# A change to a kernel

A Trainium2 kernel in raw Bass. Each change is traced through the code before it is run; then its result is given, and at the end why.

## The inputs

From the reference program:

~~~python
D_MODEL = 1024
BATCH = 1
SEQ = 256
DEPTH = 2
N_A_LAYERS = DEPTH // 2
N_B_LAYERS = DEPTH - N_A_LAYERS
PLE_DIM = 256
SSM_DIM = D_MODEL
SSM_GROUP_DIM = 16
SSM_GROUPS = SSM_DIM // SSM_GROUP_DIM
SSM_STATE = 64
SSM_CHUNK = 128
N_HEADS = 8
HEAD_DIM = 64
Q_BLOCK = 128
REL_BUCKETS = 32
REL_MAX_EXACT = REL_BUCKETS // 2
REL_MAX_DIST = 128
D_FF = 2816
CONV_WIDTH = 3
NEG_INF = -1e30
EPS = 1e-6
A_HEADS = 8
A_KV_HEADS = 2
A_WIDTH = A_HEADS * HEAD_DIM
A_KV_WIDTH = A_KV_HEADS * HEAD_DIM
IDX_HEADS = 4
IDX_DIM = 64
IDX_SCALE = (IDX_HEADS * IDX_DIM) ** -0.5
TOPK_MAX = 256
POOL_WINDOWS = (2, 4, 8, 16)
POOL_GROUP = 128
POOL_WIDTH = POOL_GROUP * len(POOL_WINDOWS)
EVEN_MIX_WIDTH = A_WIDTH + POOL_WIDTH
EVEN_IN_COLS = A_WIDTH + 2 * A_KV_WIDTH + IDX_HEADS * IDX_DIM + IDX_DIM + IDX_HEADS + POOL_WIDTH
C_HEADS = 16
C_WIDTH = C_HEADS * HEAD_DIM
D_FF_2 = -(-8 * D_MODEL // (3 * 256)) * 256
N_EVEN = (DEPTH + 1) // 2
N_ODD = DEPTH // 2
def setup_inputs(seed=0):
    out = dict(first_inputs(seed))
    for name, value in second_inputs(seed + 1).items():
        if name != "x":
            out[name + "_2"] = value
    return out
def setup_inputs(seed=0):
    import zlib
    import numpy as np
    out = dict(_drawn_inputs(seed))
    spreads = {}
    factors = {'ssm_norm': 3.835,
     'ssm_lambda_re': 8.0,
     'lambda_q1': 3.418,
     'lambda_k1': 4.62,
     'lambda_q2': 2.94,
     'lambda_k2': 4.326,
     'ple_norm': 3.691,
     'ev_q_norm_g_2': 8.0,
     'ev_k_norm_g_2': 8.0}
    for name, (base, spread) in spreads.items():
        noise = np.random.default_rng([zlib.crc32(name.encode()), seed]).standard_normal(out[name].shape)
        drawn = base * np.exp(spread * noise) if base else spread * noise
        out[name] = __import__('jax').numpy.asarray(drawn.astype(out[name].dtype))
    for name, factor in factors.items():
        out[name] = (out[name] * factor).astype(out[name].dtype)
    return out
~~~

## The kernel

This version passes the check below. Parts that the changes do not touch are left out, as marked.

~~~python
import math
from contextlib import ExitStack
import numpy as np
import concourse.bass as bass
from concourse import mybir
P = 128
D = 1024
T = 256
KT = D // P
TT = T // P
FF = 2816
STEPS = FF // (2 * P)
GROUPS, GDIM, STATE = 64, 16, 64
PAIRS = GROUPS // 2
HEADS, HD = 8, 64
SEL = 64
STICKS = 16
# ... lines 18 to 33 left out
UNITS = ["ssm", "s5", "ffn0", "ple0", "kv", "q", "diff", "ffn1", "ple1", "even", "mixed", "ffn2",
         "odd", "stick", "ffn3"]
UNIT = {n: i for i, n in enumerate(UNITS)}
SET = dict(ssm=2, s5=1, ffn0=0, ple0=0, kv=1, q=0, diff=1, ffn1=0, ple1=0, even=1, mixed=1,
# ... lines 38 to 50 left out
        self.sem, self.n, self.i, self.per = sem, 0, None, 0
# ... lines 52 to 58 left out
class Counts:
# ... lines 60 to 65 left out
    def up(self, ins, name):
        c = self.of(name)
        c.n += 1
        ins.then_inc(c.sem, 1)
    def up_and_wait(self, ins, name):
        self.up(ins, name)
        self.eng.wait_ge(self.of(name).sem, self.of(name).value())
    def tell(self, name):
        c = self.of(name)
        c.n += 1
        self.eng.sem_inc(c.sem, 1)
    def wait(self, name, k=1):
        c = self.of(name)
        c.n += k
        self.eng.wait_ge(c.sem, c.value())
# ... lines 81 to 87 left out
def program(nc, a, out):
# ... lines 89 to 91 left out
    with ctx:
        def sb(name, shape, dt=f32):
            return ctx.enter_context(nc.sbuf_tensor(name, shape, dt))
# ... lines 95 to 98 left out
        sq = sb("sq", [P, KT, T])
# ... lines 100 to 103 left out
        with nc.sbuf_tensor("mix_r", [P, MIX], f32r) as mix_r:
# ... lines 105 to 111 left out
        acc = ctx.enter_context(nc.psum_tensor("acc", [P, 4, 512], f32))
        up = [ctx.enter_context(nc.psum_tensor(f"up{i}", [P, 2, T], f32)) for i in range(2)]
        aux = [ctx.enter_context(nc.psum_tensor(f"aux{i}", [P, 512], f32)) for i in range(2)]
        eps, neg_lam, sub_g, lam_e = little[:, 0:1], little[:, 1:2], little[:, 2:3], little[:, 3:5]
# ... lines 116 to 122 left out
        def sem(name):
            if name not in sems:
                sems[name] = ctx.enter_context(nc.semaphore(name))
            return sems[name]
# ... lines 127 to 154 left out
        (d_k, d_q, d_v, d_bias, d_tmp, d_sq, d_l, d_a, d_at, d_st, d_half) = carve(
            (KT, T), (KT, T), (TT, D), (HEADS, T), (3, 2 * T), (2, 2 * T), (2, 2 * T), (2, T),
            (2, 2 * T), (64,), (P,))
        at = KT * T * 2 + TT * D + HEADS * T + 5 * 2 * T
        d_sq_r = mix_r[:, at:at + 4 * T].rearrange("p (a b) -> p a b", a=2)
        at += 2 * 2 * T + 2 * T + 2 * 2 * T + 64 + P
        d_half_r = mix_r[:, at:at + P]
        d_row = d_a.rearrange("p a b -> p (a b)")[0:HEADS, 0:384]
        d_oh = mix[0:33, 0:384 + HEADS]
        (e_v, e_k, e_q, e_pl, e_tmp, e_sq, e_l, e_a, e_at, e_mask, e_causal, e_w, e_rel, e_st, e_m8,
# ... lines 165 to 169 left out
        e_sq_r = mix_r[:, at:at + 4 * T].rearrange("p (a b) -> p a b", a=2)
        at += 2 * 2 * T
        e_half_r = mix_r[:, at:at + P]
        e_pb = e_tmp.rearrange("p a b -> p (a b)")[:, 0:4 * (16 + T)].rearrange("p (a b) -> p a b", a=4)
        (k_k, k_q, k_v, k_mask, k_tri, k_z, k_t, k_b, k_a, k_out) = carve(
# ... lines 175 to 182 left out
        def hi(name):
            return opnd[SET[name]][:, 0]
# ... lines 185 to 209 left out
        def _(pool):
# ... lines 211 to 226 left out
            for k, (f0, f1, op) in enumerate([(fr, fi, ALU.subtract), (fi, fr, ALU.add)]):
                c.up(nc.gpsimd.tensor_tensor(s_c[:, k], cr, f0, ALU.mult), "pool_step")
                c.up_and_wait(nc.gpsimd.tensor_tensor(s_cf, ci, f1, ALU.mult), "pool_step")
                c.up_and_wait(nc.gpsimd.tensor_tensor(s_c[:, k], s_c[:, k], s_cf, op), "s5_c_ready")
            def sums(n):
# ... lines 232 to 234 left out
                c.up(nc.gpsimd.tensor_tensor(m[:, :, 0], m[:, :, 0], r[:, :, 1], ALU.add), "s5_sum")
# ... lines 236 to 268 left out
            for g in range(4):
                wdt = 2 ** g
                c.up_and_wait(nc.gpsimd.tensor_tensor(dst[:, g:, 16:], src[:, g:, 16:], src[:, g:, 16 - wdt:16 + T - wdt],
                                                      ALU.add), "pool_step")
# ... lines 273 to 281 left out
        def _(act):
# ... lines 283 to 285 left out
            def high_part(s, i=None):
# ... lines 287 to 290 left out
                c.up(A(w_hi[:, s % SPLIT], ring[:, s % RING], ACT.Copy), "w_hi_ready")
# ... lines 292 to 295 left out
            def new_operand(name, squares=True):
                for m in range(KT):
                    if squares:
                        c.up(A(sq[:, m], x[:, m], ACT.Square), "sq_ready")
                    c.up(A(hi(name)[:, m], x[:, m], ACT.Copy, scale=gain(name, m)), "hi_ready")
            def from_psum(name, m, src, buf, scale=1.0):
# ... lines 302 to 304 left out
                c.up_and_wait(A(b, src, ACT.Copy, scale=scale), "act_step")
                c.up(A(hi(name)[:, m], b, ACT.Copy), "hi_ready")
            def rms(tokens=False):
                nc.scalar.preload_act_table_set("natural_log_exp_and_others")
                c.wait("ssq")
                c.up_and_wait(A(rstd[:], aux[1][:, 0:T], ACT.Ln, scale=1.0 / D, bias=eps), "act_step")
                c.up(A(rstd[:], rstd[:], ACT.Exp, scale=-0.5), "rstd")
                if tokens:
                    c.up_and_wait(A(tok[:, 2:4], aux[0][:, 0:2], ACT.Ln, scale=1.0 / D, bias=eps), "act_step")
                    c.up(A(tok[:, 2:4], tok[:, 2:4], ACT.Exp, scale=-0.5), "rstd_tok")
# ... lines 315 to 323 left out
            for m in range(KT):
                c.up(A(hi("ssm")[:, m], x[:, m], ACT.Copy, scale=gain("ssm", m)), "hi_ready")
            high_parts_to(1)
            for m in range(KT):
                c.up(A(sq[:, m], x[:, m], ACT.Square), "sq_ready")
# ... lines 329 to 334 left out
            c.up(A(w[:, 4], s_phi, ACT.Sin, scale=TWO_PI), "s5_sc")
            c.up(A(w[:, 5], s_phi, ACT.Sin, scale=TWO_PI / 2), "s5_sc")
            c.up(A(s_e[:, 2], w[:, 12], ACT.Sin, scale=TWO_PI), "s5_sc")
            c.up(A(w[:, 13], w[:, 12], ACT.Sin, scale=TWO_PI / 2), "s5_sc")
            def s5_tables(g):
                q = slice(8 * g, 8 * g + 8)
                c.wait("s5_frac")
                c.up_and_wait(A(s_cs[:, q], s_sn[:, q], ACT.Sin, scale=TWO_PI / 2), "s5_sin")
                c.up(A(s_sn[:, q], s_sn[:, q], ACT.Sin, scale=TWO_PI), "s5_sin")
# ... lines 344 to 349 left out
            def u_high(m):
                act.wait_ge(sem("up_free"), m // 2 + 1)
                c.up(A(hi("s5")[:, m], sq[:, m], ACT.Copy), "u_hi")
# ... lines 353 to 358 left out
            c.up(A(b_hi, s_b, ACT.Copy), "b_hi")
# ... lines 360 to 363 left out
            for m in range(KT):
# ... lines 365 to 368 left out
                c.up_and_wait(A(s_y[:, 1], s_y[:, 0], ACT.Gelu_apprx_tanh), "act_step")
                c.up(A(hi("s5")[:, m], s_y[:, 1], ACT.Copy), "hi_ready")
            def operand_tile(name, m):
                c.wait("x_ready")
                c.up(A(sq[:, m], x[:, m], ACT.Square), "sq_ready")
                c.up(A(hi(name)[:, m], x[:, m], ACT.Copy, scale=gain(name, m)), "hi_ready")
# ... lines 375 to 412 left out
            def pe_operand(l):
                act.wait_ge(dma[f"pe{l}"], 16)
                for k in range(2):
                    c.up(A(opnd[1][:, 0, 6 + k], f_pe[:, k], ACT.Copy), "pe_hi")
# ... lines 417 to 433 left out
            def head_norms(n, count, raw, sqb, sq_r, first, banks):
                if n < count:
                    if n >= 2:
                        act.wait_ge(sem("qk_ready"), first + n - 1)
                    c.wait("hn_raw")
                    c.up_and_wait(A(sqb[:, n % 2], raw[:, n % 3], ACT.Square), "act_step")
                    if n:
                        act.wait_ge(sem("hn_ssq"), first + n)
                    c.up(A(sq_r[:, 0], sqb[:, n % 2], ACT.Copy), "hn_sq")
                if 1 <= n <= count:
                    b = sqb[:, (n - 1) % 2]
# ... lines 445 to 447 left out
                    c.up_and_wait(A(b, banks[(n - 1) % 2], ACT.Ln, scale=1.0 / HD, bias=eps), "hn_ln")
                    c.up(A(b, b, ACT.Exp, scale=-0.5), "hn_rstd")
            def softmax_exp(n, lbuf, st):
                nk = P * (n % 2 + 1)
                c.wait("neg_max")
                b = n % 2
                for e in range(2):
                    L = lbuf[:, b].rearrange("p (c k) -> p c k", c=2)[:, e, 0:nk]
                    c.up(A(L, L, ACT.Exp, bias=st[:, 40 + 2 * b + e:41 + 2 * b + e],
                           accum_out=st[:, 44 + 2 * b + e:45 + 2 * b + e]), "exps")
            def attn_copy(n, at, per):
                nk = n % 2 + 1
                c.wait("at_ps")
                src = up[n % 2][:].rearrange("p a t -> p (a t)").rearrange("p (j k q) -> p j k q", j=per, k=4 // per)
                for j in range(per):
                    t = (n // 2) % 2
                    dst = at[:, per * t + j].rearrange("p (k q) -> p k q", k=2)[:, 0:nk, (n % 2) * P:(n % 2) * P + P]
                    c.up(A(dst, src[:, j, 0:nk], ACT.Copy), "at_sb")
            act.dma_start(f_pe[:, 0:2], a["p0"]).then_inc(dma["pe0"], 16)
            pe_operand(0)
            ffn(0, "ple0")
            ple(0, ["kv", "q"])
            S = START["kvq"]
            high_parts_to(S + 2)
            c.wait("mix_free")
            act.dma_start(d_oh, a["bias_oh"]).then_inc(dma["bias_oh"], 16)
            act.dma_start(d_half, a["halves"]).then_inc(dma["halves"], 16)
            rms(True)
            high_parts_to(S + 3)
            c.wait("bias_sb")
            act.dma_start(a["scratch"], d_row.unsqueeze(1).broadcast_to([HEADS, P, 384])).then_inc(dma["bias_w"], 16)
            act.wait_ge(dma["halves"], 16)
            c.up(A(d_half_r, d_half, ACT.Copy), "half_r")
            for n in range(8 + 1):
                high_parts_to(S + 4 + n + 2)
                if n == 4:
                    act.wait_ge(dma["bias_w"], 16)
# ... lines 485 to 508 stand in the diff
            ffn(1, "ple1")
            ple(1, ["even"])
            S = START["evin"]
            high_parts_to(S + 2)
            c.wait("mix_free")
            act.dma_start(e_half, a["halves"]).then_inc(dma["halves"], 16)
            act.dma_start(e_causal, a["causal"]).then_inc(dma["causal"], 16)
# ... lines 516 to 533 stand in the diff
                    from_psum("mixed", h, aux[h % 2][:, 0:T], e_out)
            for m in range(4):
                c.wait("pool_ps")
                from_psum("mixed", 4 + m, acc[:, m, 0:T], e_out, pcol("pscale", m, 1))
            residual("ffn2", START["evout"])
            ffn(2, "odd")
            S = START["qkv"]
            high_parts_to(S + 2)
            c.wait("mix_free")
            act.dma_start(k_mask, a["stickmask"]).then_inc(dma["stickmask"], 16)
            act.dma_start(k_tri, a["tri"]).then_inc(dma["stickmask"], 16)
            rms(True)
            for s in range(S, S + 12):
                high_parts_to(s + 2)
            high_parts_to(S + 14)
# ... lines 549 to 557 stand in the diff
                    h = n - 3
                    c.wait("log_a")
                    if h >= 2:
                        c.wait("stick_pv")
                    c.up(A(k_a[:, h % 2], k_z[:, h % 4], ACT.Exp), "a_sb")
                if n >= 6 and n % 2 == 0:
                    m = n // 2 - 3
                    act.wait_ge(sem("stick_pv"), 2 * m + 2)
                    from_psum("stick", m, aux[m % 2][:, 0:T], k_out)
            residual("ffn3", START["out"])
            ffn(3, None)
        @block.vector
        def _(dve):
            c = Counts(dve, sem)
            V = nc.vector
            def step(ins):
                c.up_and_wait(ins, "dve_step")
            def low_tile(name, m, squares=True):
                c.wait("hi_ready")
                c.up(V.scalar_tensor_tensor(lo(name)[:, m], x[:, m], gain(name, m), hi(name)[:, m].bitcast(f32),
                                            ALU.mult, ALU.subtract), "lo_ready")
                if squares:
                    add_square(m)
            def low_of(name, m, buf):
                c.wait("hi_ready")
                c.up(V.tensor_tensor(lo(name)[:, m], buf[:, m % 2], hi(name)[:, m].bitcast(f32), ALU.subtract),
                     "lo_ready")
            def add_square(m):
# ... lines 586 to 588 left out
                if m:
                    c.up(V.tensor_tensor(sq[:, 0], sq[:, 0], sq[:, m], ALU.add), "sq_sum")
            def over_rms(dst, u):
                c.up_and_wait(V.tensor_tensor(dst, up[u][:], rstd[:].unsqueeze(1).broadcast_to([P, 2, T]), ALU.mult),
# ... lines 593 to 596 left out
            def less_whole_turns(dst, src, tmp):
                step(V.tensor_scalar(tmp, src, ROUND, -ROUND, ALU.add, ALU.add))
                step(V.tensor_tensor(dst, src, tmp, ALU.subtract))
            dve.wait_ge(dma["s5_par"], 16)
            c.wait("dt")
            c.up_and_wait(V.tensor_tensor(w[:, 1], lr, w[:, 0], ALU.mult), "s5_mu")
# ... lines 603 to 607 left out
            c.tell("s5_turn")
            dve.wait_ge(dma["par"], 16)
            step(V.tensor_tensor(tok[:, 0:2], pcol("lam")[:, 0:2], pcol("lam")[:, 2:4], ALU.mult))
            c.up(V.tensor_scalar(sub_g, pcol("subln"), 1.0 - LAM_INIT, None, ALU.mult), "lam_prod")
            def s5_turns(g):
# ... lines 613 to 616 left out
                c.tell("s5_frac")
            def s5_cosines(g):
                q = slice(8 * g, 8 * g + 8)
                c.wait("s5_half")
                step(V.tensor_scalar(s_cs[:, q], s_cs[:, q], -2.0, 1.0, ALU.mult, ALU.add))
                c.tell("s5_tables")
            def s5_u_low(g):
                c.wait("u_hi", 2)
                q = slice(2 * g, 2 * g + 2)
                c.up(V.tensor_tensor(lo("s5")[:, q], sq[:, q], hi("s5")[:, q].bitcast(f32), ALU.subtract), "u_lo")
# ... lines 627 to 634 left out
            for h in (4, 2, 1):
                c.up_and_wait(V.tensor_tensor(sq[:, 0:h], sq[:, 0:h], sq[:, h:2 * h], ALU.add), "sq_sum")
# ... lines 637 to 639 left out
            step(V.tensor_scalar(neg_lam, neg_lam, -LAM_INIT, None, ALU.add))
            for s in range(4):
                if s == 0:
# ... lines 643 to 645 left out
                    step(V.tensor_scalar(w[:, 6], w[:, 6], -2.0, 1.0, ALU.mult, ALU.add))
                    step(V.tensor_tensor(w[:, 6], w[:, 6], s_mag, ALU.mult))
                    step(V.tensor_scalar(w[:, 6], w[:, 6], -1.0, None, ALU.add))
# ... lines 649 to 651 left out
                    step(V.tensor_tensor(w[:, 8], w[:, 8], w[:, 9], ALU.add))
# ... lines 653 to 655 left out
                    step(V.tensor_tensor(w[:, 9], w[:, 9], w[:, 10], ALU.add))
# ... lines 657 to 662 left out
                    step(V.tensor_scalar(s_e[:, 0], w[:, 13], -2.0, 1.0, ALU.mult, ALU.add))
                    step(V.tensor_scalar(s_e[:, 1], s_e[:, 2], -1.0, None, ALU.mult))
                    c.tell("s5_f")
# ... lines 666 to 670 left out
                over_rms(sq[:, 2 * s:2 * s + 2], s % 2)
# ... lines 672 to 680 left out
            def s5_products(n):
# ... lines 682 to 686 left out
                bu = acc[:, 2 * (n % 2):2 * (n % 2) + 2].rearrange("p e (k t) -> p e k t", t=P)
                c.up(V.tensor_tensor(by_chunk(s_m[:, n % 3]), local(s_cs, n, 4), bu, ALU.mult), "s5_prod")
                c.up(V.tensor_tensor(by_chunk(s_m[:, 3]), local(s_sn, n, 4), bu, ALU.mult), "s5_prod")
            def s5_scans(n):
                z = s_m[:, n % 3]
                def scans(chunk):
                    q = slice(chunk * P, chunk * P + P)
                    for e in range(2):
                        r = s_mag[:, 2 * n + e:2 * n + e + 1].broadcast_to([P, P])
                        for k in range(2):
                            ins = V.tensor_tensor_scan(z[:, e, k, q], r, z[:, e, k, q],
                                                       s_init[:, e, k:k + 1] if chunk else 0.0, ALU.mult, ALU.add)
# ... lines 699 to 705 left out
                c.up(V.tensor_tensor(s_init[:, :, 0], s_t[:, 0, :, 0], s_t[:, 1, :, 1], ALU.add), "dve_step")
                step(V.tensor_tensor(s_init[:, :, 1], s_t[:, 0, :, 1], s_t[:, 1, :, 0], ALU.add))
                scans(1)
                c.tell("s5_scan")
# ... lines 710 to 716 left out
            def s5_output(m):
                dve.wait_ge(sem("s5_y"), 2 * m + 2)
                c.up_and_wait(V.scalar_tensor_tensor(s_y[:, 0], sq[:, m], pcol("dskip", m, 1), aux[m % 2][:, 0:T],
                                                     ALU.mult, ALU.add), "s5_ysum")
            def s5_low(m):
                c.wait("hi_ready")
                c.up(V.tensor_tensor(lo("s5")[:, m], s_y[:, 1], hi("s5")[:, m].bitcast(f32), ALU.subtract), "lo_ready")
# ... lines 724 to 746 left out
            for m in range(KT):
                c.wait("gated")
                step(V.tensor_tensor(f_h[:, 0], up[m % 2][:, 0], f_gg[:, 0], ALU.mult))
                c.tell("up_free")
                c.up_and_wait(V.tensor_tensor(x[:, m], x[:, m], f_h[:, 0], ALU.add), "x_ready")
# ... lines 752 to 754 left out
            def ffn(l, end):
# ... lines 756 to 761 left out
                def tile(s, k, u, i, n, parity, part):
                    dve.wait_ge(sem("mm_done"), s + k + 1 if i is None else i * 6 + (s + k + 1))
                    us = f_u[:, 0:2, 2:258]
                    if conv:
                        over_rms(us, u)
                        for t in range(2):
# ... lines 768 to 774 left out
                            step(V.tensor_scalar(f_c[:, t], f_u[:, t, 2:258], w4[2], w4[3], ALU.mult, ALU.add))
                            step(V.scalar_tensor_tensor(f_c[:, t], f_u[:, t, 1:257], w4[1], f_c[:, t], ALU.mult, ALU.add))
                            ins = V.scalar_tensor_tensor(f_c[:, t], f_u[:, t, 0:256], w4[0], f_c[:, t], ALU.mult, ALU.add)
                            if t == 0:
                                c.up_and_wait(ins, "g_ready")
# ... lines 780 to 782 left out
                    else:
                        over_rms(us, u)
                        c.tell("g_ready")
# ... lines 786 to 790 left out
                    c.up_and_wait(V.tensor_tensor(hl, f_h[:, 0], hh.bitcast(f32), ALU.subtract), "h_ready")
# ... lines 792 to 803 left out
                for m in range(KT):
                    if m % 2 == 0:
                        c.wait("acc_bank") if m < KT - 2 else dve.wait_ge(sem("mm_done"), S + 33)
                    c.up_and_wait(V.tensor_tensor(x[:, m], x[:, m], acc[:, m // 2, (m % 2) * T:(m % 2) * T + T],
                                                  ALU.add), "x_ready")
# ... lines 809 to 817 left out
            def ple(l, ends):
                S = START[f"ple{l}"]
                u0 = BANK[f"ple{l}"]
                c.wait("rstd")
                for g in range(4):
                    b = 2 * (g % 2)
                    dve.wait_ge(sem("mm_done"), S + g + 2)
                    over_rms(f_u[:, b:b + 2, 2:258], (u0 + g) % 2)
                    c.tell("ple_u")
                    c.wait("gated")
                    step(V.tensor_tensor(f_c[:, b:b + 2], f_c[:, b:b + 2],
                                         acc[:, g].rearrange("p (a t) -> p a t", a=2), ALU.mult))
                    for e in range(2):
                        m = 2 * g + e
                        c.up_and_wait(V.tensor_tensor(x[:, m], x[:, m], f_c[:, b + e], ALU.add), "x_ready")
                        if m:
                            low_tile(ends[0], m - 1)
                low_tile(ends[0], KT - 1)
                c.tell("mix_free")
                for name in ends[1:]:
                    for m in range(KT):
                        low_tile(name, m, squares=False)
            def residual(name, S, u0):
                for g in range(4):
                    dve.wait_ge(sem("mm_done"), S + g + 1)
                    for e in range(2):
                        m = 2 * g + e
                        c.up_and_wait(V.tensor_tensor(x[:, m], x[:, m], up[(u0 + g) % 2][:, e], ALU.add), "x_ready")
                        if m:
                            low_tile(name, m - 1)
                    c.tell("up_free")
                low_tile(name, KT - 1)
            def values(s, u, dst, n):
# ... lines 851 to 862 stand in the diff
                nk = P * (n % 2 + 1)
                b = n % 2
                L = lbuf[:, b].rearrange("p (c k) -> p c k", c=2)[:, :, 0:nk]
                c.wait("scores")
                S2 = acc[:, 2 * b:2 * b + 2, 0:nk]
                c.up_and_wait(V.scalar_tensor_tensor(L, S2, HD ** -0.5, bias.unsqueeze(1).broadcast_to([P, 2, nk]),
                                                     ALU.mult, ALU.add), "scores_read")
                c.up(V.tensor_reduce(st[:, 40 + 2 * b:42 + 2 * b], L, AX.X, ALU.max, negate=True), "neg_max")
            def softmax_tail(n, lbuf, abuf, st, diff):
                nk = P * (n % 2 + 1)
                b = n % 2
                L = lbuf[:, b].rearrange("p (c k) -> p c k", c=2)[:, :, 0:nk]
                c.wait("exps", 2)
                if n >= 2:
                    c.wait("at_ps")
                r = st[:, 48 + 2 * b:50 + 2 * b]
                step(V.reciprocal(r, st[:, 44 + 2 * b:46 + 2 * b]))
                if diff:
                    step(V.tensor_tensor(r[:, 1:2], r[:, 1:2], neg_lam, ALU.mult))
                    step(V.tensor_scalar(L[:, 1], L[:, 1], r[:, 1:2], None, ALU.mult))
                    c.up(V.scalar_tensor_tensor(abuf[:, b, 0:nk], L[:, 0], r[:, 0:1], L[:, 1], ALU.mult, ALU.add),
                         "probs")
                else:
                    ab = abuf[:, b].rearrange("p (c k) -> p c k", c=2)
                    step(V.tensor_scalar(ab[:, 0, 0:nk], L[:, 0], r[:, 0:1], None, ALU.mult))
                    c.up(V.tensor_scalar(ab[:, 1, 0:nk], L[:, 1], r[:, 1:2], None, ALU.mult), "probs")
                dve.wait_ge(sem("probs"), c.of("probs").value())
            pe_operand()
            ffn(0, "ple0")
            ple(0, ["kv", "q"])
            S, u0 = START["kvq"], BANK["kvq"]
            c.wait("rstd_tok")
            for g in range(4):
                values(S + g, (u0 + g) % 2, d_v[:, :, g * 256:(g + 1) * 256], 256)
                c.tell("up_free")
                if g == 1:
                    c.wait("bias_ps")
                    c.up(V.tensor_copy(d_row, aux[0][0:HEADS, 0:384]), "bias_sb")
            c.wait("rstd")
            def diff_normed(n):
                c.wait("hn_rstd")
                dst = (d_k if n % 2 == 0 else d_q)[:, 2 * (n // 2):2 * (n // 2) + 2]
                c.up_and_wait(V.scalar_tensor_tensor(dst, d_tmp[:, n % 3].rearrange("p (a t) -> p a t", a=2),
                                                     pcol("qk", n % 2, 1),
                                                     d_sq[:, n % 2].rearrange("p (a t) -> p a t", a=2),
# ... lines 908 to 931 stand in the diff
                                                ALU.mult, ALU.subtract), "lo_ready")
            c.wait("at_ps", 2)
            residual("ffn1", START["wo"], BANK["wo"])
            pe_operand()
            ffn(1, "ple1")
            ple(1, ["even"])
            S, u0 = START["evin"], BANK["evin"]
            c.wait("rstd_tok")
            dve.wait_ge(sem("mm_done"), S + 1)
            for t in range(TT):
                step(V.tensor_scalar(e_v[:, t], up[u0 % 2][:, t, 0:P], tok[:, 2 + t:3 + t], None, ALU.mult))
                step(V.tensor_scalar(e_w[:, t], up[u0 % 2][:, t, P:P + 4], tok[:, 2 + t:3 + t], 1.0 / 16,
                                     ALU.mult, ALU.mult))
            c.tell("up_free")
            c.wait("rstd")
            def even_normed(n):
                c.wait("hn_rstd")
                src = e_tmp[:, n % 3].rearrange("p (a t) -> p a t", a=2)
                bc = e_sq[:, n % 2].rearrange("p (a t) -> p a t", a=2)
                if n == 0:
                    c.up_and_wait(V.scalar_tensor_tensor(e_k, src[:, 0], pcol("evqk", 0, 1), bc[:, 0],
                                                         ALU.mult, ALU.mult), "qk_ready")
                else:
                    c.up_and_wait(V.scalar_tensor_tensor(e_q[:, 2 * n - 2:2 * n], src, pcol("evqk", 1, 1), bc,
                                                         ALU.mult, ALU.mult), "qk_ready")
            def pooled_slot(g):
# ... lines 958 to 973 stand in the diff
                    step(V.max(e_m8, sc))
                    step(V.match_replace(sc, e_m8, sc, TAKEN))
                    if r in between:
                        between[r]()
# ... lines 978 to 994 stand in the diff
            for n in range(8 + 4):
                if n < 8:
                    softmax_head(n, e_l, e_st, e_mask[:, n % 2, 0:P * (n % 2 + 1)])
                if 1 <= n <= 8:
                    softmax_tail(n - 1, e_l, e_a, e_st, False)
                if n >= 7 and n % 2:
                    low_of("mixed", (n - 7) // 2, e_out)
            for m in range(3, KT):
                low_of("mixed", m, e_out)
            residual("ffn2", START["evout"], BANK["evout"])
            ffn(2, "odd")
            c.tell("mix_free")
            S, u0 = START["qkv"], BANK["qkv"]
            c.wait("rstd_tok")
            for g in range(4):
                values(S + g, (u0 + g) % 2, k_v[:, :, g * 256:(g + 1) * 256], 256)
                c.tell("up_free")
            c.wait("rstd")
            for n in range(8):
                dve.wait_ge(sem("mm_done"), S + 5 + n)
                dst = (k_k if n % 2 == 0 else k_q)[:, 2 * (n // 2):2 * (n // 2) + 2]
                over_rms(dst, (u0 + 4 + n) % 2)
                c.tell("stick_qk")
            dve.wait_ge(dma["stickmask"], 32)
            for n in range(STICKS + 3):
                if n < STICKS:
                    c.wait("z_ps")
                    if n >= 4:
                        c.wait("a_sb")
                    c.up(V.scalar_tensor_tensor(k_z[:, n % 4], acc[:, n % 2, 0:384], HD ** -0.5, k_mask,
                                                ALU.mult, ALU.add), "z_sb")
                if n >= 3:
                    h = n - 3
# ... lines 1028 to 1037 stand in the diff
                    low_of("stick", (n - 7) // 2, k_out)
            low_of("stick", 6, k_out)
            low_of("stick", 7, k_out)
            residual("ffn3", START["out"], BANK["out"])
            ffn(3, None)
        @block.tensor
        def _(pe):
            c = Counts(pe, sem)
            MM = nc.tensor.matmul
            used = [0]
            def slot_ready(s, i=None):
                pe.wait_ge(sem("w_ready"), s + 1 if i is None else i * 6 + (s + 1))
            def bank(i=None, loop_uses=0):
                u = used[0]
                used[0] += 1
                if u >= 2:
                    pe.wait_ge(sem("up_free"), u - 1 if i is None else i * 4 + (u - 1))
                return up[u % 2]
            def three(o, l_hi, l_lo, r_hi, r_lo, start, stop):
                MM(o, l_hi, r_hi, start=start, stop=False, skip_group_check=True)
                MM(o, l_lo, r_hi, start=False, stop=False, skip_group_check=True)
                return MM(o, l_hi, r_lo, start=False, stop=stop, skip_group_check=True)
            def up_slot(name, s, i=None, fresh=False, tiles=2):
# ... lines 1061 to 1063 left out
                for k in range(KT):
                    if fresh:
                        c.wait("hi_ready")
                        c.wait("lo_ready")
                    for m in range(tiles):
                        w = slice((2 * k + m) * P, (2 * k + m + 1) * P)
                        ins = three(o[:, m], w_hi[:, b, w], w_lo[:, b, w], hi(name)[:, k], lo(name)[:, k],
                                    k == 0 and m == 0, k == KT - 1)
                c.up(ins, "mm_done")
            def token_slot(name, s, fresh=False):
# ... lines 1074 to 1076 left out
                for k in range(KT):
                    if fresh:
                        c.wait("hi_ready")
                        c.wait("lo_ready")
                    for t in range(TT):
                        w = slice(2 * k * P, (2 * k + 2) * P)
                        q = slice(t * P, (t + 1) * P)
                        ins = three(o[:, t], hi(name)[:, k, q], lo(name)[:, k, q], w_hi[:, b, w], w_lo[:, b, w],
                                    k == 0 and t == 0, k == KT - 1)
                c.up(ins, "mm_done")
            def down_slot(s, ops, first, last, i=None, each=False, added=None):
                slot_ready(s, i)
                b = s % SPLIT
                for m in range(KT):
                    if added is not None and m % 2 == 0:
                        pe.wait_ge(sem("x_ready"), added + m + 2)
                    for k in range(2):
                        w = slice((8 * k + m) * P, (8 * k + m + 1) * P)
                        ins = three(acc[:, m // 2, (m % 2) * T:(m % 2) * T + T], w_hi[:, b, w], w_lo[:, b, w],
# ... lines 1096 to 1100 left out
            def rms(tokens=False, adds=KT - 1):
                c.wait("sq_sum", adds)
                ins = MM(aux[1][:, 0:T], ones, sq[:, 0], start=True, stop=True)
                if tokens:
                    for t in range(TT):
                        ins = MM(aux[0][:, t:t + 1], sq[:, 0, t * P:(t + 1) * P], ones[:, 0:1], start=True, stop=True)
# ... lines 1107 to 1118 left out
            def s5_in(n):
# ... lines 1120 to 1124 left out
                for e in range(2):
                    r = slice(32 * (2 * b + e), 32 * (2 * b + e) + 32)
                    for k in range(2):
                        ins = three(acc[:, 2 * b + e, k * T:(k + 1) * T], b_hi[r, k, m], b_lo[r, k, m],
                                    hi("s5")[r, m], lo("s5")[r, m], True, True)
# ... lines 1130 to 1194 left out
            def head_stats(n, sq_r, half_r, banks):
# ... lines 1196 to 1199 left out
                MM(banks[n % 2], half_r, sq_r[:, 0], start=True, stop=False, skip_group_check=True)
                c.up(MM(banks[n % 2], half_r, sq_r[:, 1], start=False, stop=True, skip_group_check=True), "hn_ssq")
            def transposes(n, abuf, per):
                nk = n % 2 + 1
# ... lines 1204 to 1206 left out
                for j in range(per):
                    for k in range(nk):
# ... lines 1209 to 1224 left out
            c.up(MM(aux[0][0:HEADS, 0:384], d_oh[:, 384:384 + HEADS], d_oh[:, 0:384], start=True, stop=True), "bias_ps")
            token_slot("kv", S + 2)
            token_slot("kv", S + 3)
            c.wait("hi_ready", 8)
            c.wait("lo_ready", 8)
            c.wait("half_r")
            for n in range(8 + 1):
                if n < 8:
                    up_slot("kv" if n % 2 == 0 else "q", S + 4 + n)
                if n >= 1:
                    head_stats(n - 1, d_sq_r, d_half_r, [acc[:, 0], acc[:, 1]])
            c.wait("hn_ln", 2)
            c.wait("qk_ready", 8)
            def diff_scores(n):
                h, qb = n // 2, n % 2
                if n >= 2:
                    c.wait("scores_read")
                for e in range(2):
                    r = slice(HD * e, HD * e + HD)
                    ins = MM(acc[:, 2 * (n % 2) + e, 0:P * (qb + 1)], d_q[r, h, qb * P:(qb + 1) * P],
                             d_k[r, h, 0:P * (qb + 1)], start=True, stop=True)
                c.up(ins, "scores")
            def diff_values(h):
                pe.wait_ge(sem("at_sb"), 2 * h + 2)
                if h >= 2:
# ... lines 1250 to 1266 stand in the diff
            assert used[0] == BANK["wo"]
            for g in range(4):
                up_slot("diff", S + g, fresh=(g == 0))
            ffn(1, "ffn1")
            ple(1)
            S = START["evin"]
            assert used[0] == BANK["evin"]
            token_slot("even", S, fresh=True)
            rms(True)
            banks = [aux[0][:], aux[1][:]]
            up_slot("even", S + 1)
            up_slot("even", S + 2)
# ... lines 1279 to 1285 stand in the diff
                             e_pl[r, 1 + h // 2, qb * P:(qb + 1) * P], e_pl[r, 0, 0:P * (qb + 1)],
                             start=True, stop=True)
                c.up(ins, "idx_ps")
            index_scores(0)
            up_slot("even", S + 3)
            index_scores(1)
            up_slot("even", S + 4)
            head_stats(1, e_sq_r, e_half_r, banks)
            up_slot("even", S + 5)
# ... lines 1295 to 1303 stand in the diff
                if n >= 2:
                    c.wait("scores_read")
                for e in range(2):
                    r = slice(HD * e, HD * e + HD)
                    ins = MM(acc[:, 2 * (n % 2) + e, 0:P * (qb + 1)], e_q[r, h, qb * P:(qb + 1) * P],
                             e_k[r, 0:P * (qb + 1)], start=True, stop=True)
                c.up(ins, "scores")
            at0 = 2 * HEADS
            for n in range(8 + 4):
                if n < 8:
                    even_scores(n)
                if 3 <= n < 11:
                    transposes(n - 3, e_a, 2)
                if n >= 5 and n % 2:
                    h = (n - 5) // 2
                    pe.wait_ge(sem("at_sb"), at0 + 4 * (h + 1))
                    if h >= 2:
                        pe.wait_ge(sem("hi_ready"), KT * UNIT["mixed"] + h - 1)
                    for e in range(2):
                        o = aux[h % 2][HD * e:HD * e + HD]
                        at = e_at[:, 2 * (h % 2) + e]
# ... lines 1325 to 1329 left out
                if n == 9:
                    c.wait("scores_read", 2)
                    c.wait("pooled")
                    for m in range(4):
                        c.up(MM(acc[:, m, 0:T], e_pw[:, m], e_cnt[:, m], start=True, stop=True), "pool_ps")
# ... lines 1335 to 1351 left out
            for n in range(STICKS + 4):
                if n < STICKS:
                    m, r = n // 2, slice(HD * (n % 2), HD * (n % 2) + HD)
                    if n >= 2:
                        c.wait("z_sb")
                    MM(acc[:, n % 2, 0:T], k_k[r, m, 0:P], k_q[r, m, 0:T], start=True, stop=True)
                    c.up(MM(acc[:, n % 2, T:T + P], k_k[r, m, P:T], k_q[r, m, P:T], start=True, stop=True), "z_ps")
                if 2 <= n < STICKS + 2:
# ... lines 1360 to 1363 left out
                    o, b = acc[:, 2 + h % 2], k_b[:, h % 2]
# ... lines 1365 to 1368 left out
                if n >= 4:
# ... lines 1370 to 1372 left out
                    if h % 2 == 0 and m >= 2:
                        pe.wait_ge(sem("hi_ready"), KT * UNIT["stick"] + m - 1)
# ... lines 1375 to 1443 left out
def _layout(i):
# ... lines 1445 to 1476 left out
    wb = np.concatenate([i["rel_bias"], np.full((1, HEADS), NEG, f)])
# ... lines 1478 to 1488 left out
def kernel(**inputs):
# ... lines 1490 to 1495 left out
    scratch = nc.dram_tensor("bias_rows", (HEADS * P * 384,), f32, kind="Internal").ap()
    a["scratch"] = scratch.rearrange("(h p m) -> h p m", h=HEADS, p=P)
    a["scratch_toeplitz"] = bass.AP(tensor=scratch.tensor, offset=P - 1, ap=[[383, P], [P * 384, HEADS], [1, T]])
# ... lines 1499 to 1502 left out
~~~

## The check

Each version is built for the chip and then run in the instruction-level simulator with its race detector on. The run must end, and the outputs must be finite and agree with the reference within bounds. A version can fail by a data race, a semaphore race, a deadlock, NaN or inf, wrong values, a read of memory that it has not written, or a refusal by the build. The simulator fills memory that was never written with NaN and refuses most reads of bytes that still belong to an earlier tile.

## Change 1, to the kernel above

~~~diff
--- before.py
+++ after.py
@@ -485,24 +485,24 @@
                     act.dma_start(d_bias, a["scratch_toeplitz"]).then_inc(dma["bias_r"], 16)
                 head_norms(n, 8, d_tmp, d_sq, d_sq_r, 0, [acc[:, 0], acc[:, 1]])
             high_parts_to(S + 14)
-            for n in range(2 * HEADS + 9):
-                if n < 2 * HEADS:
-                    softmax_exp(n, d_l, d_st)
-                if 3 <= n < 2 * HEADS + 3:
-                    attn_copy(n - 3, d_at, 1)
-                if n % 2 and 5 <= n < 2 * HEADS + 5:
-                    h = (n - 5) // 2
+            for n in range(2 * HEADS + 10):
+                if n % 2 and 7 <= n < 2 * HEADS + 7:
+                    h = (n - 7) // 2
                     c.wait("pv")
                     c.up(A(sq[:, h], aux[h % 2][:, 0:T], ACT.Copy), "o_raw")
                     c.up(A(d_q[:, h], aux[h % 2][:, 0:T], ACT.Square), "o_sq")
-                if n % 2 == 0 and 8 <= n < 2 * HEADS + 8:
-                    h = n // 2 - 4
+                if n % 2 and 9 <= n < 2 * HEADS + 9:
+                    h = (n - 9) // 2
                     c.wait("o_ssq")
                     c.up_and_wait(A(d_q[:, h], aux[h % 2][:, T:2 * T], ACT.Ln, scale=1.0 / P, bias=eps), "o_ln")
                     c.up(A(d_q[:, h], d_q[:, h], ACT.Exp, scale=-0.5), "o_rstd")
-                if n % 2 == 0 and n >= 10:
+                if n % 2 and n >= 11:
                     c.wait("o_norm")
-                    c.up(A(hi("diff")[:, n // 2 - 5], sq[:, n // 2 - 5], ACT.Copy, scale=sub_g), "hi_ready")
+                    c.up(A(hi("diff")[:, (n - 11) // 2], sq[:, (n - 11) // 2], ACT.Copy, scale=sub_g), "hi_ready")
+                if 3 <= n < 2 * HEADS + 3:
+                    attn_copy(n - 3, d_at, 1)
+                if n < 2 * HEADS:
+                    softmax_exp(n, d_l, d_st)
             residual("ffn1", START["wo"])
             act.dma_start(f_pe[:, 0:2], a["p1"]).then_inc(dma["pe1"], 16)
             pe_operand(1)
@@ -516,18 +516,23 @@
             act.dma_start(e_cnt, a["count"]).then_inc(dma["causal"], 16)
             act.dma_start(e_pw, a["pool_w"]).then_inc(dma["causal"], 16)
             rms(True)
+            e_relu = e_at.rearrange("p a b -> p (a b)").rearrange("p (q h k) -> p q h k", q=2, h=4)
             for n in range(3 + 1):
                 high_parts_to(S + (3, 5, 6, 8)[n])
+                if n in (1, 2):
+                    nk = P * n
+                    c.wait("idx_ps")
+                    c.up(A(e_relu[:, n - 1, :, 0:nk], acc[:, 0:4, 0:nk], ACT.Relu), "idx_relu")
                 if n == 0:
                     act.wait_ge(dma["halves"], 32)
                     c.up(A(e_half_r, e_half, ACT.Copy), "half_r")
                 head_norms(n, 3, e_tmp, e_sq, e_sq_r, 8, [aux[0][:], aux[1][:]])
             high_parts_to(S + 9)
             for n in range(8 + 5):
+                if 3 <= n < 11:
+                    attn_copy(n - 3, e_at, 2)
                 if n < 8:
                     softmax_exp(n, e_l, e_st)
-                if 3 <= n < 11:
-                    attn_copy(n - 3, e_at, 2)
                 if n >= 6 and n % 2 == 0:
                     c.wait("pv")
                     h = n // 2 - 3
@@ -549,9 +554,8 @@
             nc.scalar.preload_act_table_set("natural_log_exp_and_others")
             for n in range(STICKS + 5):
                 if n < STICKS:
-                    c.wait("z_sb")
+                    c.wait("z_abs")
                     t = k_t[:, n % 2]
-                    c.up_and_wait(A(t, k_z[:, n % 4], ACT.Abs), "act_step")
                     c.up_and_wait(A(t, t, ACT.Exp, scale=-1.0), "act_step")
                     c.up(A(t, t, ACT.Ln, bias=1.0), "log1p")
                 if 3 <= n < STICKS + 3:
@@ -851,12 +855,11 @@
                 dve.wait_ge(sem("mm_done"), s + 1)
                 for t in range(TT):
                     step(V.tensor_scalar(dst[:, t], up[u][:, t, 0:n], tok[:, 2 + t:3 + t], None, ALU.mult))
-            def head_raw(n, s, u, tmp, sqb, sq_r, normed=None):
+            def head_raw(n, s, u, tmp):
                 dve.wait_ge(sem("mm_done"), s + 1)
                 over_rms(tmp[:, n % 3].rearrange("p (a t) -> p a t", a=2), u)
                 c.tell("hn_raw")
-                if normed and n >= 2:
-                    normed(n - 2)
+            def head_low(n, sqb, sq_r):
                 c.wait("hn_sq")
                 c.up(V.tensor_tensor(sq_r[:, 1], sqb[:, n % 2], sq_r[:, 0].bitcast(f32), ALU.subtract), "hn_lo")
             def softmax_head(n, lbuf, st, bias):
@@ -908,24 +911,26 @@
                                                      ALU.mult, ALU.mult), "qk_ready")
             for n in range(8 + 2):
                 if n < 8:
-                    head_raw(n, S + 4 + n, (u0 + 4 + n) % 2, d_tmp, d_sq, d_sq_r, diff_normed)
-                else:
+                    head_raw(n, S + 4 + n, (u0 + 4 + n) % 2, d_tmp)
+                if n >= 2:
                     diff_normed(n - 2)
+                if n < 8:
+                    head_low(n, d_sq, d_sq_r)
             dve.wait_ge(dma["bias_r"], 16)
-            for n in range(2 * HEADS + 9):
+            for n in range(2 * HEADS + 10):
                 if n < 2 * HEADS:
                     h = n // 2
                     bias = d_bias[:, h, 0:T] if n % 2 else d_bias[:, h, P:T]
                     softmax_head(n, d_l, d_st, bias)
                 if 1 <= n <= 2 * HEADS:
                     softmax_tail(n - 1, d_l, d_a, d_st, True)
-                if n % 2 and n >= 9:
-                    h = (n - 9) // 2
+                if n % 2 == 0 and 10 <= n < 2 * HEADS + 10:
+                    h = (n - 10) // 2
                     c.wait("o_raw")
                     c.wait("o_rstd")
                     c.up(V.tensor_tensor(sq[:, h], sq[:, h], d_q[:, h], ALU.mult), "o_norm")
-                if n % 2 == 0 and n >= 10:
-                    h = n // 2 - 5
+                if n % 2 and n >= 11:
+                    h = (n - 11) // 2
                     dve.wait_ge(sem("o_norm"), h + 1)
                     c.wait("hi_ready")
                     c.up(V.scalar_tensor_tensor(lo("diff")[:, h], sq[:, h], sub_g, hi("diff")[:, h].bitcast(f32),
@@ -958,16 +963,14 @@
                 dve.wait_ge(sem("mm_done"), S + 6 + g)
                 over_rms(e_u[:, 2 * g:2 * g + 2, 16:], (u0 + 5 + g) % 2)
                 c.tell("pool_in")
+            e_relu = e_at.rearrange("p a b -> p (a b)").rearrange("p (q h k) -> p q h k", q=2, h=4)
             def index(qb, between):
                 nk = P * (qb + 1)
                 sc = e_mask[:, qb, 0:nk]
-                c.wait("idx_ps")
-                step(V.tensor_copy(sc, e_causal[:, qb, 0:nk]))
+                c.wait("idx_relu")
                 for h in range(4):
-                    rel = acc[:, h, 0:nk]
-                    step(V.tensor_scalar(e_rel[:, 0:nk], rel, 0.0, e_w[:, qb, h:h + 1], ALU.max, ALU.mult))
-                    step(V.tensor_tensor(sc, sc, e_rel[:, 0:nk], ALU.add))
-                c.tell("idx_read")
+                    step(V.scalar_tensor_tensor(sc, e_relu[:, qb, h, 0:nk], e_w[:, qb, h:h + 1],
+                                                sc if h else e_causal[:, qb, 0:nk], ALU.mult, ALU.add))
                 if -1 in between:
                     between[-1]()
                 for r in range(SEL // 8):
@@ -978,17 +981,21 @@
                 step(V.tensor_scalar(sc, sc, TAKEN / 2, NEG, ALU.is_gt, ALU.mult))
                 step(V.tensor_tensor(sc, sc, e_causal[:, qb, 0:nk], ALU.add))
             def raw(n, s):
-                head_raw(n, S + s, (u0 + s) % 2, e_tmp, e_sq, e_sq_r)
+                head_raw(n, S + s, (u0 + s) % 2, e_tmp)
+            def low(n):
+                head_low(n, e_sq, e_sq_r)
             raw(0, 1)
             step(V.tensor_copy(e_pl[:, 0], e_tmp[:, 0, T:2 * T]))
+            low(0)
             for b in (e_u, e_pa):
                 step(V.memset(b[:, :, 0:16], 0.0))
             dve.wait_ge(sem("mm_done"), S + 3)
             over_rms(e_pl[:, 1:3], (u0 + 2) % 2)
             c.tell("idx_ready")
             dve.wait_ge(dma["causal"], 48)
-            index(0, {3: lambda: raw(1, 3), 6: lambda: even_normed(0)})
-            index(1, {-1: lambda: raw(2, 4), 2: lambda: even_normed(1), 5: lambda: pooled_slot(0)})
+            index(0, {4: lambda: raw(1, 3), 7: lambda: low(1)})
+            even_normed(0)
+            index(1, {-1: lambda: raw(2, 4), 1: lambda: low(2), 3: lambda: even_normed(1), 5: lambda: pooled_slot(0)})
             even_normed(2)
             step(V.memset(e_pb[:, :, 0:16], 0.0))
             pooled_slot(1)
@@ -1028,10 +1035,13 @@
                     c.wait("remain")
                     c.up(V.tensor_tensor(k_z[:, h % 4], k_z[:, h % 4], acc[:, 2 + h % 2, 0:384], ALU.subtract),
                          "log_a")
+                if n < STICKS:
+                    dve.wait_ge(sem("z_sb"), n + 1)
+                    c.up(V.scalar_tensor_tensor(k_t[:, n % 2], k_z[:, n % 4], -1.0, k_z[:, n % 4], ALU.mult, ALU.max),
+                         "z_abs")
                 if 1 <= n <= STICKS:
                     c.wait("log1p")
                     h = n - 1
-                    dve.wait_ge(sem("z_sb"), n)
                     c.up(V.scalar_tensor_tensor(k_b[:, h % 2], k_z[:, h % 4], 0.0, k_t[:, h % 2], ALU.max, ALU.add),
                          "brk")
                 if n >= 7 and n % 2:
@@ -1250,17 +1260,17 @@
                     pe.wait_ge(sem("o_ln"), h - 1)
                 ins = head_values(h, aux[h % 2], d_v[:, :, h * P:(h + 1) * P], d_at[:, h % 2], P)
                 c.up(ins, "pv")
-            for n in range(2 * HEADS + 6):
+            for n in range(2 * HEADS + 7):
                 if n < 2 * HEADS:
                     diff_scores(n)
                 if 3 <= n < 2 * HEADS + 3:
                     transposes(n - 3, d_a, 1)
-                if n % 2 and n >= 7:
-                    h = (n - 7) // 2
+                if n % 2 == 0 and n >= 8:
+                    h = n // 2 - 4
                     c.wait("o_sq")
                     c.up(MM(aux[h % 2][:, T:2 * T], ones, d_q[:, h], start=True, stop=True), "o_ssq")
-                if n % 2 and 5 <= n < 2 * HEADS + 5:
-                    diff_values((n - 5) // 2)
+                if n % 2 == 0 and 6 <= n < 2 * HEADS + 6:
+                    diff_values(n // 2 - 3)
             c.wait("scores_read", 2)
             c.wait("at_sb", 2)
             S = START["wo"]
@@ -1279,7 +1289,7 @@
             c.wait("half_r")
             head_stats(0, e_sq_r, e_half_r, banks)
             def index_scores(qb):
-                c.wait("idx_read" if qb else "idx_ready")
+                c.wait("idx_relu" if qb else "idx_ready")
                 for h in range(4):
                     r = slice(HD * (h % 2), HD * (h % 2) + HD)
                     ins = MM(acc[:, h, 0:P * (qb + 1)],
@@ -1295,9 +1305,8 @@
             up_slot("even", S + 6)
             head_stats(2, e_sq_r, e_half_r, banks)
             c.wait("hn_ln", 2)
-            c.wait("qk_ready")
-            c.wait("qk_ready", 2)
-            c.wait("idx_read")
+            c.wait("idx_relu")
+            c.wait("qk_ready", 3)
             pe.wait_ge(sem("up_free"), BANK["evout"])
             def even_scores(n):
                 h, qb = n // 2, n % 2
~~~

### Trace

1. Hunks in order.
 - Act diff loop: 26 trips, now o_raw/o_sq, o_ln/o_rstd, hi, `attn_copy`, `softmax_exp`; touches `aux`, `sq`, `d_q`, `d_at`.
 - Act even part: new `e_relu` view of `e_at`, a Relu of `acc[:, 0:4, 0:nk]`, semaphore `idx_relu`; `attn_copy` before `softmax_exp`.
 - Act stick loop: Abs removed, waits `z_abs`.
 - DVE: `head_raw` split into `head_raw` and `head_low`; diff loop lags moved; `index` reads `e_relu`; the even schedule moved; new `z_abs` op writing `k_t`.
 - PE: diff lags moved, 23 trips; `idx_read` replaced by `idx_relu`.

2. Diff trip numbers.
 - PE: pv(h) at n=2h+6 (h=7 at 20), o_ssq(h) at 2h+8 (h=7 at 22, the last trip).
 - Act: `o_raw`/`o_sq` at 2h+7 (21), `o_ln`/`o_rstd` at 2h+9 (23), hi at 2h+11 (25, last).
 - DVE: `o_norm` at 2h+10 (24), lo at 2h+11 (25, last).
 All eight heads occur once on each side, so the counts match.

3. Is `d_at[:, h%2]` overwritten before pv(h-2) has read it? `attn_copy(2h)` runs at Act n=2h+3. The wait on "pv" for h-2 falls at 2(h-2)+7 = 2h+3, the same trip. For h=2 that is n=7: the pv block now stands first in the loop body, so pv(0) is waited before the copy. The moved block closes it; had it stayed after the copy, there would be a race.

4. The `aux` banks.
 - pv(2) at PE n=10 writes `aux[0]`. PE waited `o_sq` for head 0 at n=8, and `o_raw` precedes it on Act, a strict FIFO. `pe.wait_ge(sem("o_ln"), h - 1)` holds it for Ln(0), Act n=9.
 - o_ssq(h) writes the upper half of the bank only after `c.wait("o_sq")`.
 - `d_q[:, h]` is overwritten by Ln after `o_ssq`, hence after PE read it.
 No bank is shared in time.

5. Deadlock in the diff loop, middle trip 12.
 - PE 12: scores(12) need scores_read(10); transposes(9) need probs(9) of DVE 10; o_ssq(2) needs `o_sq` of Act 11; pv(3) needs `o_ln` count 2, head 1, Act 11, and at_sb 8, i.e. copy 7 at Act 10.
 - Act 11 starts with pv(2) of PE 10, o_ssq(1) of PE 10, `o_norm`(0) of DVE 10.
 - DVE 10 reaches `o_norm`(0) after tail(9), which needs exps(9) of Act 9 and at_ps(7) of PE 10, and `o_rstd`(0) of Act 9.
 - Act 11 then copies index 8, from PE 11's transposes, which need probs(8) of DVE 9.
 - DVE 11's lo(0) needs hi(0), in the front of Act 11.
 Every edge goes back to an earlier trip or an earlier part of the same trip. No cycle. At the ends, Act 25 needs `o_norm`(7) of DVE 24, and DVE 24 needs `o_rstd`(7) of Act 23; both exist.

6. The qk loop on DVE: raw(n), `diff_normed(n - 2)`, low(n) for n=2..7, then two normed calls. The old `head_raw` ran exactly this order inside itself, so the split changes nothing here.

7. `e_relu` shape. `e_at[:, 2 * (h % 2) + e]` reaches index 3, and `attn_copy` splits a row as two keys blocks by 256 queries, so `e_at` is 4 by 512 = 2048 floats = 2·4·256. The view fits. At n=1 nk=128, qb=0; at n=2 nk=256, qb=1; the matmuls wrote `acc[:, h, 0:P * (qb + 1)]`, the same extents. ScalarE may read fp32 PSUM, and the Trainium skill's errata page says one instruction may read several PSUM banks. Relu stands in every table set.

8. Does another tile lie on `e_at` while it holds the Relu? Its carve is left out. In the old code `attn_copy` wrote it from trip 3 of the loop, while pooling was still allowed to run (`pooled` is waited at PE n=9), so the pool tiles are separate; `e_tmp` and `e_sq` have own names in the list. The first Act write follows `c.wait("mix_free")`. The later `attn_copy(0)` follows `neg_max(0)`, which DVE issues after both index passes. Ordered on the printed lines.

9. Even-section progress.
 - Act n=0: hn_sq(0). DVE: low(0), e_pl, `idx_ready`. PE: head_stats(0), index_scores(0).
 - Act n=1: `idx_ps` 1, Relu, idx_relu 1. PE: slot S+3, index_scores(1) after idx_relu 1. DVE index(0): raw(1,3) at r=4 gives hn_raw. Act head_norms(1): hn_ssq 9, hn_sq(1), rstd(0). DVE low(1) at r=7 (the last of eight rounds), then `even_normed(0)`.
 - Act n=2: the Relu comes before head_norms(2), whose `qk_ready` target is 8+2-1 = 9, met by even_normed(0). DVE index(1) needs idx_relu 2, already given; raw(2,4) follows it and feeds head_norms(2). Act then needs hn_ssq 10, from head_stats(1), which needs low(1), done.
 - low(2) at r=1, normed(1) at r=3, pooled slot at r=5. Act n=3 gives rstd(2) for `even_normed(2)`.
 Could Act's `idx_ps` wait starve weights PE needs? Slot S+3 precedes index_scores(1), and `high_parts_to(S + 5)` precedes that wait. No cycle is seen; the body of `high_parts_to` is left out.

10. `acc` reuse: index_scores(1) waits idx_relu 1, even_scores(0) follows the second PE wait, value 2. The `qk_ready` wait of 3 equals the old 1+2. `idx_relu` has one incrementing engine, so DVE and PE, each with its own count, meet no ambiguous increment.

11. The new sum: `causal + relu(rel)*w`, accumulated in the old order with the same operations. `sc if h else e_causal` initializes `sc` at h=0, and each `step` waits, so the in-place chain is ordered. Old `e_rel` has no reader left in the printed lines. `e_sq[:, 0]` is rewritten by Square(2) only after even_normed(0).

12. Even attention: copy 2h at Act 2h+3; pv(h-2) is waited at 2(h-2)+6 = 2h+2, the previous trip. Moving the copy ahead of the exp is safe: its at_ps comes from PE n, whose transposes need only probs(n-3).

13. Stick `k_t`. max(-z, z) is |z|, so the values agree with Abs. DVE waits z_sb n+1 before reading `k_z`. Slot n%2 was last written by Act Ln(n-2), waited through `log1p` at DVE n-1, and read by brk(n-2) on DVE itself; the z_sb(n) completion wait stands between on an in-order engine. brk's removed wait for z_sb n was met at trip n-1; at n=16 the value 16 was waited at n=15.

14. Stick progress, n=8: DVE's z_abs(8) now follows `remain`(5), from PE 7, which needs brk(5) of DVE 6; a_sb(4) comes from Act 7, needing z_abs(7). Act 8 then waits z_abs(8). All go backward. First trips n=0..2 have no `remain`. PE still counts its own z_sb.

15. Weighing. The riskiest access is `attn_copy` into `d_at` at Act 2h+3; the moved `c.wait("pv")` closes it. The Relu in `e_at` closes through `neg_max`. What remains is unseen aliasing and the hidden weight pacing; neither shows a fault. The forecast is a pass.

Verdict before the run: it passes the check (chance of passing: 87 in 100).

### Result

The version passed the check.

## Why change 1 passed

A near version deadlocked:

~~~text
DeadlockException: Deadlock detected!
simulate(): machine quiescent with 47 timeline(s) still parked — deadlock:
  core 0 I-1093: parked on SemWait { wait: SyncWait { sync_type: semaphore, id: 183, ant_name: Some("o_norm"), wait_mode: sem_ge_imm, wait_value: Some(9), wait_reg: None }, receive_overhead_ns: 8 }
  core 0 I-13063: parked on SemWait { wait: SyncWait { sync_type: semaphore, id: 121, ant_name: Some("w_ready"), wait_mode: sem_ge_reg, wait_value: None, wait_reg: Some("SP_tmp_70") }, receive_overhead_ns: 0 }
[cut]
~~~

From that version to this one:

~~~diff
--- before.py
+++ after.py
@@ -504,6 +504,4 @@
                 if n < 2 * HEADS:
                     softmax_exp(n, d_l, d_st)
-            c.wait("o_norm")
-            c.up(A(hi("diff")[:, HEADS - 1], sq[:, HEADS - 1], ACT.Copy, scale=sub_g), "hi_ready")
             residual("ffn1", START["wo"])
             act.dma_start(f_pe[:, 0:2], a["p1"]).then_inc(dma["pe1"], 16)
~~~

The loop is stretched and its lags shifted, so an easy break is a `wait` with no increment to meet it. `for n in range(2 * HEADS + 10)` runs n = 0 to 25. Under `if n % 2 and n >= 11`, the wait `c.wait("o_norm")` is met at n = 11, 13, …, 25: eight times, for heads 0 to 7. The range's end at 25 lets the last head's copy happen inside the loop, at `(25 - 11) // 2 = 7`.

The near version kept the same loop and added, after it, another `c.wait("o_norm")` and a copy of head `HEADS - 1`. `wait` adds one to its own count, so this ninth wait asks for 9. `o_norm` is raised once per head, eight times in all. The message shows exactly that: `o_norm`, `wait_value: Some(9)`, parked. The Act queue then never reaches `residual("ffn1", START["wo"])` and the later weight splits; the `w_ready` wait is likely stuck behind it, as are the others, though the message does not tie them.

The rule comes from the code and the message: a `sem_ge` wait above the total of all increments never passes. Here waits and increments are both eight.

On a chip. No chip run of this version is shown, and a pass in the simulator leaves that open.

The trace in hindsight. The forecast was right. Step 2 decided it: "hi at 2h+11 (25, last)" against eight `o_norm` increments, which is the count the near version broke.

Step 3 is false where it says "had it stayed after the copy, there would be a race". The copy of index 2h waits for `at_ps` from transposes at PE trip 2h+3, while pv(h-2) is issued at PE trip 2h+2, and the Trainium skill's PSUM page says matmuls complete in program order. That wait orders the copy too (not run). Step 15 repeats the claim as what closes the riskiest access.

Step 12 is too narrow where it says the transposes "need only probs(n-3)": `even_scores(n)` stands before them in PE trip n and waits for `scores_read` of n-2. That edge also goes back to an earlier trip, so the step's conclusion stands.

Steps 7 and 8 rested on the left-out carve, step 9 on `high_parts_to`, and step 14 on the left-out PE lines. The pass settles those doubts for the simulator only.

To carry over. When a software-pipelined loop is lengthened and its lags shifted, list the trips of every guarded wait, add any wait left after the loop, and compare the total with the increments of that semaphore.
